# A change to a kernel

A Trainium2 kernel in raw Bass. Each change is traced through the code before it is run; then its result is given, and at the end why.

## The inputs

From the reference program:

~~~python
D_MODEL = 1024
BATCH = 1
SEQ = 256
DEPTH = 2
N_MIXERS = 2
N_A = (DEPTH + 1) // N_MIXERS
N_B = DEPTH // N_MIXERS
S5_WIDTH = D_MODEL
S5_GROUP = 16
S5_GROUPS = S5_WIDTH // S5_GROUP
S5_STATE = 64
S5_CHUNK = 128
S5_DT_MIN = 1e-3
S5_DT_MAX = 1e-1
N_HEADS = 8
HEAD_DIM = D_MODEL // N_HEADS
ATTN_WIDTH = N_HEADS * HEAD_DIM
MOBA_BLOCK = 256
MOBA_TOPK = 3
Q_BLOCK = 128
ROPE_THETA = 500000.0
ROT_DIM = HEAD_DIM // 4
D_FF = 2816
MACARON_WEIGHT = 0.5
EPS = 1e-6
GRID_W = 64
HEAD_DIM_2 = 64
ROPE_THETA_2 = 10000.0
NEG_INF = -1e30
A_HEADS = 8
A_KV_HEADS = 2
B_HEADS = 8
B_BRANCHES = ((128, 1), (512, 4), (2048, 16))
NUM_BUCKETS = 32
REL_MAX_DISTANCE = 1024
C_HEADS = 16
C_Q_RANK = 256
C_KV_RANK = 128
C_NOPE_DIM = 64
C_ROPE_DIM = 32
C_V_DIM = 64
D_FF_2 = 4 * D_MODEL
A_Q_W = A_HEADS * HEAD_DIM_2
A_KV_W = A_KV_HEADS * HEAD_DIM_2
B_W = B_HEADS * HEAD_DIM_2
AB_IN_W = A_Q_W + 2 * A_KV_W + 3 * B_W
AB_OUT_IN = A_Q_W + B_W
C_QK_DIM = C_NOPE_DIM + C_ROPE_DIM
def setup_inputs(seed=0):
    out = dict(first_inputs(seed))
    for name, value in second_inputs(seed + 1).items():
        if name != "x":
            out[name + "_2"] = value
    return out
def setup_inputs(seed=0):
    import zlib
    import numpy as np
    out = dict(_drawn_inputs(seed))
    spreads = {}
    factors = {'ffn_norm': 3.06,
     'mix_norm': 4.856,
     's5_a_re': 8.0,
     'moba_q_norm': 8.0,
     'moba_k_norm': 8.0,
     'norm_mix_g_2': 7.587,
     'norm_mlp_g_2': 2.716,
     'a_q_norm_g_2': 8.0,
     'a_k_norm_g_2': 8.0,
     'rel_bias_2': 3.854,
     'c_q_norm_g_2': 8.0,
     'c_kv_norm_g_2': 8.0,
     'final_norm_g_2': 2.713}
    for name, (base, spread) in spreads.items():
        noise = np.random.default_rng([zlib.crc32(name.encode()), seed]).standard_normal(out[name].shape)
        drawn = base * np.exp(spread * noise) if base else spread * noise
        out[name] = __import__('jax').numpy.asarray(drawn.astype(out[name].dtype))
    for name, factor in factors.items():
        out[name] = (out[name] * factor).astype(out[name].dtype)
    return out
~~~

## The kernel

This version passes the check below. Parts that the changes do not touch are left out, as marked.

~~~python
from contextlib import ExitStack
import numpy as np
import concourse.bass as bass
from concourse import mybir
ALU = mybir.AluOpType
ACT = mybir.ActivationFunctionType
AX = mybir.AxisListType
F32 = mybir.dt.float32
F32R = mybir.dt.float32r
BF16 = mybir.dt.bfloat16
P = 128
T = 256
TT = T // P
D = 1024
KT = D // P
CH = 2048
EPS = 1e-6
NSLOT = 3
NROW = 3
FFN_IT = 2816 // (2 * P)
MLP_IT = 4096 // (2 * P)
BODY = 6
NP_S5 = 32
NC = T // 2
NEG = -1e30
AB_ORDER = (0, 3, 1, 4, 2, 5, 6, 7, 8)
PI = 3.1415925
STAGES = [("ffn0", 3 * FFN_IT), ("s5", 12), ("ffn1", 3 * FFN_IT), ("ffn2", 3 * FFN_IT), ("moba", 16),
          ("ffn3", 3 * FFN_IT), ("ab", 13), ("mlp0", 2 * MLP_IT), ("mla", 9), ("mlp1", 2 * MLP_IT)]
FIRST = {}
N_CHUNKS = 0
# ... lines 32 to 34 left out
NORM_OF = {name: k for k, (name, _) in enumerate(STAGES)}
BEFORE = {}
# ... lines 37 to 42 left out
N_NORMS = len(STAGES) + 1
C_GAIN = 0
C_SD = C_GAIN + N_NORMS * KT
C_A = C_SD + KT
C_ID = C_A + 3 * NP_S5
C_RM = C_ID + P
C_RC = C_RM + 2 * TT * 16
C_RA = C_RC + 2 * TT * 16
C_END = C_RA + 2 * TT * 32
G_MQ, G_MK, G_AQ, G_AK, G_CQ, G_CKV, G_END = 0, 128, 256, 320, 384, 640, 768
def build(nc, wstream, xT, params, tgain, s5b, s5c, causal, onehot, logn, relb, out, scratch):
    ctx = ExitStack()
    sems = {}
    def S(name):
        if name not in sems:
            sems[name] = ctx.enter_context(nc.semaphore(name))
        return sems[name]
    at = [16512]
    def sb(name, shape, dt=F32, where=None):
        size = (2 if dt == BF16 else 4) * int(np.prod(shape[1:]))
        off = at[0] if where is None else where
        if where is None:
            at[0] += (size + 31) // 32 * 32
        return nc.alloc_sbuf_tensor_at(name, shape, dt, offset=off)
    with ctx:
        raw = sb("raw", [P, NSLOT, CH])
        whi = sb("whi", [P, NSLOT, CH], F32R)
        wlo = sb("wlo", [P, NSLOT, CH], F32R)
        h = sb("h", [P, KT, T])
        at[0] += 448
        xhi = sb("xhi", [P, KT, T], F32R)
        xlo = sb("xlo", [P, KT, T], F32R)
        gs = sb("gs", [P, 2, T])
        us = sb("us", [P, 2, T])
        at[0] += 32
        hid_at = at[0]
        hhi = sb("hhi", [P, 2, 2, T], F32R)
        hlo = sb("hlo", [P, 2, 2, T], F32R)
        sq_at = at[0]
        sq = sb("sq", [P, KT, T])
        hhi2 = sb("hhi2", [P, 2, T], F32R, where=sq_at + 4096)
        hlo2 = sb("hlo2", [P, 2, T], F32R, where=sq_at + 6144)
        par = sb("par", [P, C_END])
        ones = sb("ones", [P, P])
        power = sb("power", [P, 3])
        rstd = sb("rstd", [P, T])
        rtok = sb("rtok", [P, TT])
        base_r = at[0]
        Ec = sb("Ec", [P, NP_S5, NC])
        Es = sb("Es", [P, NP_S5, NC])
        BT = sb("BT", [P, 32, P])
        CL = sb("CL", [P, 2, 2, NP_S5, 32])
        K0 = sb("K0", [P, KT, P])
        lb_at = at[0]
        LB = sb("LB", [P, 2, 2, NP_S5, 32])
        assert at[0] <= nc.sbuf_usable_end, at[0]
        bt_at = base_r + 2 * 4 * NP_S5 * NC
        etmp = sb("etmp", [P, NP_S5, 64], where=bt_at)
# ... lines 101 to 103 left out
        UNIT = 2 * 2 * NC * 4
        places = [lb_at + n * UNIT for n in range(8)] + [hid_at + n * UNIT for n in range(4)]
        t1, t2, gst, p1, p2 = [[sb(f"{name}_{b}", [P, 2, 2, NC], where=places.pop(0)) for b in range(n)]
                               for name, n in (("t1", 2), ("t2", 2), ("gst", 2), ("p1", 3), ("p2", 2))]
        assert at[0] <= nc.sbuf_usable_end, at[0]
        at[0] = base_r
        at[0] += 64
        yhi = sb("yhi", [P, KT, T], F32R)
        ylo = sb("ylo", [P, KT, T], F32R)
        qT_at = at[0]
        qT = sb("qT", [P, 16, T])
        kT_at = at[0]
        kT = sb("kT", [P, 16, T])
        vtok = sb("vtok", [P, TT, D])
# ... lines 118 to 121 left out
        trr = [sb(f"trr{b}", [P, TT, 4]) for b in range(NROW)]
        krp = sb("krp", [P, TT, 96])
        mx = [sb(f"mx{b}", [P, TT]) for b in range(2)]
        nmx = [sb(f"nmx{b}", [P, TT]) for b in range(2)]
        rs = [sb(f"rs{b}", [P, TT]) for b in range(2)]
        rinv = [sb(f"rinv{b}", [P, TT]) for b in range(2)]
        lg_at = at[0]
        lg = [sb(f"lg{b}", [P, TT, T]) for b in range(2)]
        pm = [sb(f"pm{b}", [P, TT, T]) for b in range(2)]
        pT = [sb(f"pT{b}", [P, TT, T]) for b in range(2)]
        assert at[0] <= nc.sbuf_usable_end, at[0]
        qtok = sb("qtok", [P, TT, 8, 96], where=lg_at)
        cqhi = sb("cqhi", [P, 2, T], F32R, where=lg_at + 6144)
# ... lines 135 to 144 left out
        ps = ctx.enter_context(nc.psum_tensor("ps", [P, 8, 512], F32))
        block = ctx.enter_context(nc.Block())
        ident = par[:, C_ID:C_ID + P]
        def gain(k, j):
            return par[:, C_GAIN + k * KT + j:C_GAIN + k * KT + j + 1]
        def rope(c, n):
            v = par[:, c:c + 2 * TT * n].rearrange("p (a t n) -> p a t n", a=2, t=TT)
            return v[:, 0], v[:, 1]
        def at_iter(base, per, i):
            return base if i is None else i * per + base
        whi_b = [whi[:, s, :].rearrange("p (k m) -> p k m", k=KT) for s in range(NSLOT)]
        wlo_b = [wlo[:, s, :].rearrange("p (k m) -> p k m", k=KT) for s in range(NSLOT)]
        whi_d = [whi[:, s, :].rearrange("p (f m) -> p f m", f=2) for s in range(NSLOT)]
        wlo_d = [wlo[:, s, :].rearrange("p (f m) -> p f m", f=2) for s in range(NSLOT)]
        def hid_hi(b):
            return hhi2[:, :, :] if b == 2 else hhi[:, b, :, :]
        def hid_lo(b):
            return hlo2[:, :, :] if b == 2 else hlo[:, b, :, :]
        def bank2(b):
            return ps[:, b, :].rearrange("p (m t) -> p m t", m=2)
        def both(v):
            return v.unsqueeze(1).to_broadcast([P, 2, T])
        def half_bank(b, m):
            return ps[:, b, m * T:(m + 1) * T]
        names = ("dt", "x", "th", "k", "r", "s", "sh", "c", "mag", "lr", "li", "nr", "den", "cr", "ci",
                 "tA", "tB", "mag2", "e2c", "e2s")
        Q = {n: sm[:, i, :] for i, n in enumerate(names)}
# ... lines 172 to 174 left out
        def turn(e, g):
            return e[:, 2 * g:2 * g + 2, :].unsqueeze(2).to_broadcast([P, 2, 2, NC])
        def row(dst, W=256, norm=None, rope=None, v=None, dup=False, rev=False):
            return dict(dst=dst, W=W, norm=norm, rope=rope, v=v, dup=dup, rev=rev)
        def reversed_tiles(v):
            return v.rearrange("p m (t c) -> p (m t) c", t=TT)[:, :, ::-1]
        RM, RA, RC = (C_RM, 16), (C_RA, 32), (C_RC, 16)
        AB_ROWS = ([row(("q", 2 * q), norm=(4, 64, G_AQ), rope=(0, 4, 64, *RA)) for q in range(2)]
        + [row(("k", 0), W=128, norm=(2, 64, G_AK), rope=(0, 2, 64, *RA), v=(128, 128, 0), dup=True)]
        + [row(("q", 4 + 2 * q), rev=True) for q in range(2)] + [row(("k", 2 + 2 * q)) for q in range(2)]
        + [row(None, v=(0, 256, 128 + 256 * q)) for q in range(2)])
        TOK = {
# ... lines 187 to 199 left out
        HEADS = {
# ... lines 201 to 211 left out
        for hs in HEADS.values():
            for n, hd in enumerate(hs):
                hd["n_bias"] = sum(x["bias"] is not None for x in hs[:n])
        def n_keys(hd, t):
            return (t + 1) * P if hd["bias"] == "mask" else T
# ... lines 217 to 230 left out
        def tk_ready(st, c):
            if c["rope"]:
                return S(st + "_roped"), c["n_rope"] + 1
            if c["norm"]:
                return S(st + "_normed"), normed_upto(st, c)
            return S(st + "_tk"), 2 * c["n_dst"] + 2
        def evacuated(st, c):
            if c["v"]:
                return S(st + "_evac"), sum(x["v"] is not None for x in TOK[st][:c["q"] + 1])
            return S(st + "_tk"), 2 * c["n_dst"] + 2
        def normed_upto(st, c):
            return sum(TT * x["norm"][0] for x in TOK[st][:c["q"] + 1] if x["norm"])
        def token_major(k):
            return k < len(STAGES) and STAGES[k][0] in TOK
        def roots_upto(k):
            return sum(not token_major(n) for n in range(k + 1))
        @block.sync
        def _(sp):
            def load(n, i, slot):
                if i is not None or n >= NSLOT:
                    sp.wait_ge(S("wlo_ready"), at_iter(n - NSLOT + 1, NSLOT, i))
                src = wstream[n] if i is None else wstream[bass.ds(i * NSLOT + n, 1)].rearrange("o p c -> (o p) c")
                sp.dma_start(raw[:, slot, :], src).then_inc(S(f"raw_landed{slot}"), 16)
            load(0, None, 0)
# ... lines 255 to 269 left out
        def _(pool):
            n_chain = [0]
            def chain(ins):
                n_chain[0] += 1
                ins.then_inc(S("pool_chain"), 1)
                pool.wait_ge(S("pool_chain"), n_chain[0])
            def norm_scale(k):
                for b in range(4):
                    pool.wait_ge(S("squared"), 4 * k + b + 1)
                    if b:
                        chain(pool.tensor_tensor(sq[:, 0:2, :], sq[:, 0:2, :], sq[:, 2 * b:2 * b + 2, :], ALU.add))
                    else:
                        chain(pool.tensor_tensor(sq[:, 0, :], sq[:, 0, :], power[:, 2:3].to_broadcast([P, T]), ALU.add))
                pool.tensor_tensor(sq[:, 0, :], sq[:, 0, :], sq[:, 1, :], ALU.add).then_inc(S("ss_summed"), 1)
                if token_major(k):
                    pool.wait_ge(S("ms_copied"), [n for n in range(k + 1) if token_major(n)].index(k) + 1)
                    pool.tensor_tensor(rtok[:, :], rtok[:, :], power[:, 0:1].to_broadcast([P, TT]), ALU.pow)\
                        .then_inc(S("rtok_ready"), 1)
            def token_rows(st):
                rows = [c for c in TOK[st] if c["dst"]]
                def roots(c):
                    b = c["n_dst"] % NROW
                    hn, w, _g = c["norm"]
                    pool.wait_ge(S(st + "_sq"), c["n_norm"] + 1)
                    ms = tred[b][:, :, 0:hn]
                    chain(pool.tensor_scalar(ms, ms, 1.0 / w, EPS, ALU.mult, ALU.add))
                    pool.tensor_tensor(trr[b][:, :, 0:hn], ms,
                                       power[:, 0:1].unsqueeze(2).to_broadcast([P, TT, hn]), ALU.pow)\
                        .then_inc(S(st + "_root"), 1)
# ... lines 299 to 315 left out
                for n, c in enumerate(rows):
                    follows_norm = n > 0 and rows[n - 1]["norm"]
                    if c["norm"] and not follows_norm:
                        roots(c)
                    if n + 1 < len(rows) and c["norm"] and rows[n + 1]["norm"]:
# ... lines 321 to 323 left out
            def normalise(st):
                for s in range(len(HEADS[st])):
                    b = s % 2
                    pool.wait_ge(S(st + "_exp"), 2 * s + 2)
                    chain(pool.tensor_tensor(rinv[b][:, :], rs[b][:, :], power[:, 1:2].to_broadcast([P, TT]), ALU.pow))
                    pool.tensor_tensor(pm[b][:, :, :], pm[b][:, :, :],
                                       rinv[b][:, :].unsqueeze(2).to_broadcast([P, TT, T]), ALU.mult)\
                        .then_inc(S(st + "_pn"), 1)
            pool.memset(ones[:, :], 1.0 / D).then_inc(S("ones_set"), 1)
            pool.memset(power[:, 2:3], EPS * D / P)
            pool.memset(power[:, 1:2], -1.0)
            chain(pool.memset(power[:, 0:1], -0.5))
            norm_scale(0)
            pool.dma_start(braw[:, :, :, :], s5b.rearrange("p (r q n) -> p r q n", r=2, q=NP_S5)).then_inc(S("b_loaded"), 16)
            chain(pool.memset(LB[:, :, :, :, :], 0.0))
            chain(pool.memset(CL[:, :, :, :, :], 0.0))
# ... lines 340 to 378 left out
            def times_lambda(dst_re, dst_im, re, im, op_re, op_im):
                for dst, x, y, op in ((dst_re, re, im, op_re), (dst_im, im, re, op_im)):
                    chain(pool.tensor_tensor(dst, x, lr, ALU.mult))
                    chain(pool.tensor_tensor(tmp, y, li, ALU.mult))
                    chain(pool.tensor_tensor(dst, dst, tmp, op))
# ... lines 384 to 390 left out
            def add_turned(g):
                a, o = t1[g % 2], t2[g % 2]
                pool.wait_ge(S("s5_t"), g + 1)
                pool.tensor_tensor(a[:, :, 0, :], a[:, :, 0, :], o[:, :, 1, :], ALU.add).then_inc(S("s5_a"), 1)
                pool.tensor_tensor(a[:, :, 1, :], a[:, :, 1, :], o[:, :, 0, :], ALU.subtract).then_inc(S("s5_a"), 1)
# ... lines 396 to 437 left out
        def _(pe):
            def mm(o, l, r, first, last):
                return pe.matmul(o, l, r, start=first, stop=last, skip_group_check=True)
            def mm3(o, lhi, llo, rhi, rlo, first, last):
                mm(o, lhi, rhi, first, False)
                mm(o, lhi, rlo, False, False)
                return mm(o, llo, rhi, False, last)
            def chunk_ready(n, i):
                pe.wait_ge(S("wlo_ready"), at_iter(n + 1, BODY, i))
            def proj(n, i, bank, operand=None, wait_k=None, first_k=0, stop_k=None):
                ohi, olo = operand or (xhi, xlo)
                slot = n % NSLOT
                chunk_ready(n, i)
                for m in range(2 if stop_k is None else 1):
                    for k in range(first_k if m == 0 else 0, stop_k or KT):
                        if m == 0 and wait_k:
                            pe.wait_ge(*wait_k(k))
                        w = slice(m * P, (m + 1) * P)
                        last = mm3(half_bank(bank, m), whi_b[slot][:, k, w], wlo_b[slot][:, k, w],
                                   ohi[:, k, :], olo[:, k, :], k == 0, k == KT - 1)
                if stop_k is None:
                    last.then_inc(S("w_used"), 1)
            def proj_first(n, bank, wait_k, operand=None):
                ohi, olo = operand or (xhi, xlo)
                slot = n % NSLOT
                chunk_ready(n, None)
                for k in range(KT):
                    pe.wait_ge(*wait_k(k))
                    for m in range(2):
                        w = slice(m * P, (m + 1) * P)
                        last = mm3(half_bank(bank, m), whi_b[slot][:, k, w], wlo_b[slot][:, k, w],
                                   ohi[:, k, :], olo[:, k, :], k == 0 and m == 0, k == KT - 1)
                last.then_inc(S("w_used"), 1)
            def proj_tok(n, bank, W, wait_k=None):
                slot = n % NSLOT
                chunk_ready(n, None)
                order = [(tt, k) for k in range(KT) for tt in range(TT)] if wait_k else \
                    [(tt, k) for tt in range(TT) for k in range(KT)]
                for tt, k in order:
                    if tt == 0 and wait_k:
                        pe.wait_ge(*wait_k(k))
                    t = slice(tt * P, (tt + 1) * P)
                    last = mm3(ps[:, bank, tt * 256:tt * 256 + W], xhi[:, k, t], xlo[:, k, t],
                               whi_b[slot][:, k, 0:W], wlo_b[slot][:, k, 0:W],
                               k == 0 and (tt == 0 or not wait_k), k == KT - 1)
                last.then_inc(S("w_used"), 1)
            def x_wait(k_norm):
                return lambda k: (S("xlo_ready"), KT * k_norm + k + 1)
            def stats(k, tok=False):
                pe.wait_ge(S("ss_summed"), k + 1)
                if k == 0:
                    pe.wait_ge(S("ones_set"), 1)
                if tok:
                    for tt in range(TT):
                        last = mm(ps[:, 7, tt:tt + 1], sq[:, 0, tt * P:(tt + 1) * P], ones[:, 0:1], True, True)
                else:
                    last = mm(ps[:, 7, 0:T], ones[:, :], sq[:, 0, :], True, True)
                last.then_inc(S("ss_done"), 1)
            def down(st, n, i0, i, b, first=False, final=False):
                chunk_ready(n, i)
                slot = n % NSLOT
                per = 2 if st.startswith("ffn") else 3
                pe.wait_ge(S("hidden_lo_ready"), at_iter(BEFORE[st]["hlo"] + i0 + 1, per, i))
                for dt in range(KT):
                    for f in range(2):
                        w = slice(dt * P, (dt + 1) * P)
                        last = mm3(half_bank(dt // 2, dt % 2), whi_d[slot][:, f, w], wlo_d[slot][:, f, w],
                                   hid_hi(b)[:, f, :], hid_lo(b)[:, f, :], first and f == 0 and dt % 2 == 0,
                                   final and f == 1)
                    if final and dt % 2 == 1 and dt < KT - 1:
                        last.then_inc(S("acc_done"), 1)
                last.then_inc(S("w_used"), 1)
            def start_stage(k):
                if k == 0:
                    pe.wait_ge(S("ones_set"), 1)
                else:
                    pe.wait_ge(S("h_ready"), 4 * k)
            def ffn(st):
                F, k = FIRST[st], NORM_OF[st]
                proj_first(F, 4, x_wait(k))
                start_stage(k)
                proj(F + 1, None, 5)
                stats(k)
                def body(i):
                    for u in range(2):
                        b, n = (1 + u) % 2, F + 2 + 3 * u
                        proj(n, i, 4 + 2 * b)
                        if u == 0 and i is None:
                            pe.wait_ge(S("root_ready"), roots_upto(k))
                        proj(n + 1, i, 5 + 2 * b)
                        down(st, n + 2, u, i, u, first=u == 0 and i is None)
                body(None)
                with pe.Fori(1, (FFN_IT - 1) // 2) as i:
                    body(i)
                down(st, F + 3 * FFN_IT - 1, FFN_IT - 1, None, (FFN_IT - 1) % 2, final=True)
            def mlp(st):
                F, k = FIRST[st], NORM_OF[st]
                proj_first(F, 4, x_wait(k))
                stats(k)
                start_stage(k)
                def body(i):
                    for u in range(3):
                        n = F + 1 + 2 * u
                        proj(n, i, 4 + (1 + u) % 3)
                        down(st, n + 1, u, i, u, first=u == 0 and i is None)
                body(None)
                with pe.Fori(1, (MLP_IT - 1) // 3) as i:
                    body(i)
                down(st, F + 2 * MLP_IT - 1, MLP_IT - 1, None, (MLP_IT - 1) % 3, final=True)
            def s5():
                F, k = FIRST["s5"], NORM_OF["s5"]
                def turn_B(f):
                    if f >= 4:
                        pe.wait_ge(S("s5_bt"), f - 3)
                    r, i = f // 4, f // 2 % 2
                    for jj in range(4):
                        j = 4 * (f % 2) + jj
                        last = pe.transpose(ps[:, f % 4, jj * P:(jj + 1) * P],
                                            LB[:, r, i, 4 * j:4 * j + 4, :].rearrange("p a b -> p (a b)"), ident)
                    last.then_inc(S("s5_bT"), 1)
                proj_first(F, 4, x_wait(k))
                start_stage(k)
                pe.wait_ge(S("s5_prepared"), 1)
                pe.wait_ge(S("par_loaded"), 16)
                for f in range(4):
                    turn_B(f)
                stats(k)
                proj(F + 1, None, 5)
                for f in range(4, 8):
                    turn_B(f)
                proj(F + 2, None, 6)
                pe.wait_ge(S("s5_bt"), 5)
                for pr in range(NP_S5):
                    j, r = pr // 4, pr % 4
                    for ri in range(2):
                        last = pe.matmul(ps[32 * r:32 * r + 32, 0, 32 * j:32 * j + 32], LB[:, ri, 1, pr, :],
                                         CL[:, ri, 0, pr, :], start=ri == 0, stop=ri == 1, skip_group_check=True)
                last.then_inc(S("s5_bT"), 1)
                pe.wait_ge(S("root_ready"), roots_upto(k))
                proj(F + 3, None, 7)
                pe.wait_ge(S("s5_k0"), 4)
                pe.wait_ge(S("s5_bt"), 8)
                def drive(g):
                    if g < 3:
                        pe.wait_ge(S("s5_u"), (1, 2, 4)[g])
                    else:
                        pe.wait_ge(S("s5_t"), g - 2)
                    j = g // 2
                    for rr in range(2):
                        rows = slice(32 * (2 * (g % 2) + rr), 32 * (2 * (g % 2) + rr) + 32)
                        for ri in range(2):
                            for i in range(2):
                                last = pe.matmul(ps[:, 2 + 2 * (g % 3) + rr, ri * NC:(ri + 1) * NC],
                                                 BT[rows, 16 * ri + 8 * i + j, :], sq[rows, j, i:T:2],
                                                 start=i == 0, stop=i == 1, skip_group_check=True)
                    last.then_inc(S("s5_v"), 1)
                def read_out(g):
                    j = g // 2
                    if g % 2 == 0:
                        if j >= 2:
                            pe.wait_ge(S("s5_yd"), j - 1)
                        mm(ps[:, j % 2, 0:T:2], K0[:, j, :], sq[:, j, 0:T:2], True, False)
                    pe.wait_ge(S("s5_h"), 2 * g + 2)
                    for rr in range(2):
                        r = 2 * (g % 2) + rr
                        rows = slice(32 * r, 32 * r + 32)
                        for ri in range(2):
                            mm(ps[rows, j % 2, 2:T:2], CL[:, ri, 1, 4 * j + r, :],
                               p1[g % 3][:, rr, ri, 0:NC - 1], False, ri == 1)
                        for ri in range(2):
                            last = mm(ps[rows, j % 2, 1:T:2], CL[:, ri, 0, 4 * j + r, :],
                                      p1[g % 3][:, rr, ri, :], False, ri == 1)
                    last.then_inc(S("s5_y"), 1)
                for g in range(3):
# ... lines 612 to 617 left out
                for q in range(1, 4):
                    proj(F + 4 + q, None, 4 + q)
                proj_first(F + 8, 0, lambda k: (S("s5_ylo"), k // 2 + 1), operand=(yhi, ylo))
                for q in range(1, 4):
                    proj(F + 8 + q, None, q, operand=(yhi, ylo))
            def transposes(st, c):
                n = c["n_dst"]
                b, bank = n % NROW, 2 + n % 2
                pe.wait_ge(*tk_ready(st, c))
                if n >= 2:
                    pe.wait_ge(S(st + "_rowT"), n - 1)
                src = tsq[b] if c["dup"] else tk[b]
                for m in range(2):
                    for t in range(TT):
                        if c["dst"][0] == "ckv" and m == 1:
                            o, x = ps[0:96, bank, T + t * P:T + (t + 1) * P], krp[:, t, :]
                        else:
                            o, x = ps[:, bank, m * T + t * P:m * T + (t + 1) * P], src[:, t, m * P:(m + 1) * P]
                        last = pe.transpose(o, x, ident)
                last.then_inc(S(st + "_rowt"), 1)
            def project_rows(st):
                F, k = FIRST[st], NORM_OF[st]
                rows = TOK[st]
                waiting = []
                for c in rows:
                    q = c["q"]
                    if q >= 3:
                        pe.wait_ge(*evacuated(st, rows[q - 3]))
                    proj_tok(F + q, 4 + q % 3, c["W"] + (c["v"][1] if c["v"] and c["dst"] else 0),
                             wait_k=x_wait(k) if q == 0 else None)
                    if q == 0:
                        start_stage(k)
                        stats(k, tok=True)
                        if st == "ab":
                            dilated_rows()
                    if len(waiting) == NROW or (waiting and not c["dst"]):
                        transposes(st, waiting.pop(0))
                    if c["dst"]:
                        waiting.append(c)
                for c in waiting[:1] if st == "mla" else waiting:
                    transposes(st, c)
            def attention(st, o_banks):
                F, hs = FIRST[st], HEADS[st]
                n = len(hs)
                FO = F + len(TOK[st]) + (3 if st == "mla" else 0)
                def head_ready(k):
                    return S(st + "_olo"), k + 1
                def turn(s):
                    pe.wait_ge(S(st + "_pn"), s + 1)
                    if s >= 2:
                        pe.wait_ge(S(st + "_ptc"), s - 1)
                    for kt in range(TT):
                        for t in range(TT):
                            if n_keys(hs[s], t) <= kt * P:
                                continue
                            last = pe.transpose(ps[:, 2 + s % 2, kt * T + t * P:kt * T + (t + 1) * P],
                                                pm[s % 2][:, t, kt * P:(kt + 1) * P], ident)
                    last.then_inc(S(st + "_pt"), 1)
                def pv(s):
                    hd = hs[s]
                    pe.wait_ge(S(st + "_ptc"), s + 1)
                    if hd["tile"] >= 2:
                        pe.wait_ge(S(st + "_olo"), hd["tile"] - 1)
                    for kt in range(TT):
                        q0 = kt * P if hd["bias"] == "mask" else 0
                        o = ps[hd["row"]:hd["row"] + hd["dv"], 4 + hd["tile"] % 2, q0:T]
                        last = pe.matmul(o, vtok[:, kt, hd["v"]:hd["v"] + hd["dv"]], pT[s % 2][:, kt, q0:T],
                                         start=kt == 0, stop=kt == TT - 1, skip_group_check=True)
                    last.then_inc(S(st + "_pv"), 1)
                def scores(s):
                    hd = hs[s]
                    if s >= 2:
                        pe.wait_ge(S(st + "_exp"), 2 * (s - 1))
                    for t in range(TT):
                        w = n_keys(hd, t)
                        last = pe.matmul(ps[:, s % 2, t * T:t * T + w], hd["q"][:, t * P:(t + 1) * P], hd["k"][:, 0:w],
                                         start=True, stop=True, skip_group_check=True)
                    last.then_inc(S(st + "_sc"), 1)
                if st == "mla":
# ... lines 697 to 700 left out
                else:
                    pe.wait_ge(S(st + "_rowT"), sum(c["dst"] is not None for c in TOK[st]))
                    pe.wait_ge(S(st + "_evac"), sum(c["v"] is not None for c in TOK[st]))
                    if st == "ab":
                        pe.wait_ge(S("bvec_ready"), 1)
                for s in range(n + 3):
# ... lines 707 to 712 left out
                    if s >= n and s < n + 2:
                        k0, k1 = ((0, 4), (4, 6))[s - n]
                        proj(FO, None, o_banks[0], operand=(yhi, ylo), wait_k=head_ready, first_k=k0, stop_k=k1)
                for q in range(4):
                    proj(FO + q, None, o_banks[q], operand=(yhi, ylo), wait_k=head_ready if q == 0 else None,
                         first_k=6 if q == 0 else 0)
            def dilated_rows():
                pe.wait_ge(S("rb_loaded"), 48)
                pe.matmul(ps[0:8, 1, :], rb[:, :], oh[:, :], start=True, stop=True).then_inc(S("bvec_sum"), 1)
            def mla_up():
                F = FIRST["mla"] + 2
# ... lines 724 to 759 left out
                def keys():
                    chunk_ready(F + 2, None)
                    slot = (F + 2) % NSLOT
                    for m in range(8):
                        w = slice(m * P, (m + 1) * P)
                        last = mm3(half_bank(4 + m // 2, m % 2), whi[:, slot, w], wlo[:, slot, w],
                                   ckhi[:, :], cklo[:, :], True, True)
                        if m % 2 == 1:
                            last.then_inc(S("mla_kn"), 1)
                def values(tt):
                    slot = (F + 2) % NSLOT
                    pe.wait_ge(S("mla_qtok"), 2 * (2 + tt) + 2)
                    t = slice(tt * P, (tt + 1) * P)
                    for half in range(2):
                        c = slice(1024 + 512 * half, 1536 + 512 * half)
                        last = mm3(ps[:, 2 * tt + half, :], ckhi[:, t], cklo[:, t], whi[:, slot, c],
                                   wlo[:, slot, c], True, True)
                        last.then_inc(S("mla_v") if (tt, half) != (1, 1) else S("w_used"), 1)
                up(0)
# ... lines 779 to 805 left out
            for n, j in enumerate((0, 1, 6, 7)):
                if j == 6:
                    pe.wait_ge(S("final_sq"), 4)
                last = mm(ps[:, 7, 0:T], ones[:, :], sq[:, j, :], n == 0, n == 3)
            last.then_inc(S("ss_done"), 1)
        @block.scalar
        def _(act):
            def split_hi(n, i=None):
                slot = n % NSLOT
                act.wait_ge(S(f"raw_landed{slot}"), at_iter(16 * (n // NSLOT + 1), 16 * BODY // NSLOT, i))
                if i is not None or n >= NSLOT:
                    act.wait_ge(S("w_used"), at_iter(n - NSLOT + 1, BODY, i))
                act.copy(whi[:, slot, :], raw[:, slot, :]).then_inc(S("whi_ready"), 1)
# ... lines 819 to 831 left out
            def out_projection(st, F):
                for q in range(3):
                    split_hi(F + q + 2)
                x_high(NORM_OF[st] + 1, before_last=lambda: split_hi(F + 5))
            def root(k):
                act.wait_ge(S("ss_done"), k + 1)
                if token_major(k):
                    act.copy(rtok[:, :], ps[:, 7, 0:TT]).then_inc(S("ms_copied"), 1)
                else:
                    act.activation(rstd[:, :], ps[:, 7, 0:T], ACT.Sqrt).then_inc(S("root_ready"), 1)
            def silu(st, i0, i):
                act.wait_ge(S("gate_scaled"), at_iter(BEFORE[st]["gs"] + i0 + 1, 2, i))
                act.activation(gs[:, :, :], gs[:, :, :], ACT.Silu).then_inc(S("gate_activated"), 1)
            def hidden(st, i0, i, b, per, n_old):
                act.wait_ge(S("hidden_ready"), at_iter(BEFORE[st]["hid"] + i0 + 1, per, i))
                if n_old is not None:
                    act.wait_ge(S("w_used"), at_iter(n_old + 1, BODY, i))
                act.copy(hid_hi(b), us[:, :, :]).then_inc(S("hidden_hi_ready"), 1)
            def ffn(st):
                F = FIRST[st]
                split_hi(F + 2)
                root(NORM_OF[st])
                split_hi(F + 3)
                silu(st, 0, None)
                hidden(st, 0, None, 0, 2, None)
                with act.Fori(0, (FFN_IT - 1) // 2) as i:
                    for u in range(2):
                        c = F + 2 + 3 * u
                        split_hi(c + 2, i)
                        split_hi(c + 3, i)
                        silu(st, 1 + u, i)
                        hidden(st, 1 + u, i, (1 + u) % 2, 2, F + 3 * (1 + u) - 2)
                        split_hi(c + 4, i)
                split_hi(F + 3 * FFN_IT + 1)
                x_high(NORM_OF[st] + 1)
            def mlp(st):
                F = FIRST[st]
# ... lines 869 to 880 left out
            def s5_angles():
                act.wait_ge(S("par_loaded"), 16)
                act.activation(Q["dt"], log_dt, ACT.Exp).then_inc(S("s5_dt"), 1)
                act.wait_ge(S("s5_x"), 1)
                act.activation(Q["mag"], Q["x"], ACT.Exp).then_inc(S("s5_mag"), 1)
                act.wait_ge(S("s5_red"), 1)
                act.activation(Q["s"], Q["r"], ACT.Sin).then_inc(S("s5_sin"), 1)
                act.activation(Q["sh"], Q["r"], ACT.Sin, scale=0.5).then_inc(S("s5_sin"), 1)
            def s5():
                F, k = FIRST["s5"], NORM_OF["s5"]
                def copy_B(f):
                    act.wait_ge(S("s5_bT"), f + 1)
                    act.copy(BT[:, 4 * f:4 * f + 4, :], ps[:, f % 4, :].rearrange("p (a b) -> p a b", a=4))\
                        .then_inc(S("s5_bt"), 1)
# ... lines 895 to 922 left out
            def project_rows(st):
                F, k = FIRST[st], NORM_OF[st]
                waiting = []
                def evacuate(c):
                    q, bank = c["q"], 4 + c["q"] % 3
                    act.wait_ge(S("w_used"), F + q + 1)
                    if q == 0:
# ... lines 930 to 952 left out
                def turned(c):
# ... lines 954 to 957 left out
                    if kind in "qk":
# ... lines 959 to 962 left out
                        else:
                            act.copy(dst, bank2(bank)).then_inc(S(st + "_rowT"), 1)
                    elif kind == "cq":
                        act.copy(cqhi[:, :, :], bank2(bank)).then_inc(S("mla_cqhi"), 1)
                    else:
                        act.copy(ckhi[:, :], half_bank(bank, 0)).then_inc(S("mla_ckhi"), 1)
                        act.copy(kT[64:96, 0, :], half_bank(bank, 1)[64:96]).then_inc(S("mla_kr"), 1)
                for q, c in enumerate(TOK[st]):
                    split_hi(F + q + 2)
                    if q == 0:
                        root(k)
                    if st == "mla" and q == 1:
                        turned(waiting.pop(0))
                    evacuate(c)
                    if len(waiting) == NROW or (waiting and not c["dst"]):
                        turned(waiting.pop(0))
                    if c["dst"]:
                        waiting.append(c)
                if st == "mla":
                    split_hi(F + 4)
                for c in waiting:
                    turned(c)
            def attention(st):
# ... lines 986 to 1023 left out
            def mla_up():
                F = FIRST["mla"] + 2
                def queries(u):
                    for tt in range(TT):
                        if tt == 1 and u % 2 == 1:
                            act.wait_ge(S("w_used"), F + u // 2 + 1)
                        else:
                            act.wait_ge(S("mla_up"), 3 * (u // 2) + 2 * (u % 2) + tt + 1)
                        if u >= 2 and tt == 0:
                            act.wait_ge(S("mla_qt"), 2 * (u - 1))
                        act.copy(qtok[:, tt, 4 * (u % 2):4 * (u % 2) + 4, :],
                                 ps[:, 2 * (u % 2) + tt, 0:384].rearrange("p (h d) -> p h d", h=4))\
                            .then_inc(S("mla_qtok"), 1)
                def turned_unit(u):
                    for m in range(2):
                        act.wait_ge(S("mla_qt"), 2 * u + m + 1)
                        act.copy(qT[0:96, 4 * u + 2 * m:4 * u + 2 * m + 2, :], bank2(4 + 2 * (u % 2) + m)[0:96])\
                            .then_inc(S("mla_qTc"), 1)
# ... lines 1042 to 1081 left out
        def _(dve):
            n_chain = [0]
            def chain(ins):
                n_chain[0] += 1
                ins.then_inc(S("dve_chain"), 1)
                dve.wait_ge(S("dve_chain"), n_chain[0])
            def split_lo(n, i=None):
                slot = n % NSLOT
                dve.wait_ge(S("whi_ready"), at_iter(n + 1, BODY, i))
                dve.tensor_tensor(wlo[:, slot, :], raw[:, slot, :], whi[:, slot, :], ALU.subtract)\
                    .then_inc(S("wlo_ready"), 1)
            def x_low(k, j):
                dve.wait_ge(S("xhi_ready"), KT * k + j + 1)
                dve.scalar_tensor_tensor(out=xlo[:, j, :], in0=h[:, j, :], scalar=gain(k, j), in1=xhi[:, j, :],
                                         op0=ALU.mult, op1=ALU.subtract).then_inc(S("xlo_ready"), 1)
# ... lines 1097 to 1110 left out
            def inverse_root(k):
                n = roots_upto(k)
                dve.wait_ge(S("root_ready"), n)
                dve.reciprocal(rstd[:, :], rstd[:, :]).then_inc(S("rstd_ready"), 1)
                dve.wait_ge(S("rstd_ready"), n)
            def gate(st, i0, i, b, n_gate):
                dve.wait_ge(S("w_used"), at_iter(n_gate + 1, BODY, i))
                if i0 > 0:
                    dve.wait_ge(S("hidden_ready"), at_iter(BEFORE[st]["hid"] + i0, 2, i))
                dve.tensor_tensor(gs[:, :, :], bank2(4 + 2 * b), both(rstd[:, :]), ALU.mult)\
                    .then_inc(S("gate_scaled"), 1)
# ... lines 1122 to 1137 left out
            def acc_landed(st, n):
                return lambda b: (S("acc_done"), BEFORE[st]["acc"] + b + 1) if b < 3 else (S("w_used"), n)
            def ffn(st):
                F, k = FIRST[st], NORM_OF[st]
                split_lo(F + 2)
                inverse_root(k)
                gate(st, 0, None, 0, F)
                split_lo(F + 3)
                hidden(st, 0, None, 0, 2, F + 1)
                with dve.Fori(0, (FFN_IT - 1) // 2) as i:
                    for u in range(2):
                        c = F + 2 + 3 * u
                        split_lo(c + 2, i)
                        gate(st, 1 + u, i, (1 + u) % 2, c)
                        split_lo(c + 3, i)
                        hidden(st, 1 + u, i, (1 + u) % 2, 2, c + 1)
                        split_lo(c + 4, i)
                n = F + 3 * FFN_IT
                advance(k + 1, 0.5, range(4), acc_landed(st, n), lambda b: split_lo(n + 1) if b == 1 else None)
# ... lines 1157 to 1169 left out
            def out_projection(st, F, banks):
                advance(NORM_OF[st] + 1, 1.0, banks, lambda b: (S("w_used"), F + b + 1),
                        before=lambda b: split_lo(F + b + 2))
            def s5_coefficients():
                TT_, TS = dve.tensor_tensor, dve.tensor_scalar
# ... lines 1175 to 1217 left out
                def turn_back(g):
                    b = g % 2
                    dve.wait_ge(S("s5_v"), g + 1)
                    if g >= 2:
                        dve.wait_ge(S("s5_scan"), 4 * (g - 1))
                        dve.wait_ge(S("s5_a"), 2 * (g - 1))
                    v = ps[:, 2 + 2 * (g % 3):4 + 2 * (g % 3), 0:2 * NC].rearrange("p r (i c) -> p r i c", i=2)
                    dve.tensor_tensor(t1[b][:, :, :, :], v, turn(Ec, g), ALU.mult)
                    dve.tensor_tensor(t2[b][:, :, :, :], v, turn(Es, g), ALU.mult).then_inc(S("s5_t"), 1)
                def skip(j):
                    dve.wait_ge(S("s5_y"), 2 * j + 2)
                    dve.scalar_tensor_tensor(out=sq[:, j, :], in0=sq[:, j, :], scalar=par[:, C_SD + j:C_SD + j + 1],
                                             in1=half_bank(j % 2, 0), op0=ALU.mult, op1=ALU.add)\
                        .then_inc(S("s5_yd"), 1)
                def gelu_low(j):
                    dve.wait_ge(S("s5_ghi"), j + 1)
                    dve.tensor_tensor(xlo[:, j, :], sq[:, j, :], xhi[:, j, :], ALU.subtract).then_inc(S("s5_glo"), 1)
# ... lines 1235 to 1272 left out
            def project_rows(st):
                F, k = FIRST[st], NORM_OF[st]
                for q, c in enumerate(TOK[st]):
                    split_lo(F + q + 2)
                    if st == "ab" and q == 0:
                        dve.wait_ge(S("bvec_sum"), 1)
                        dve.wait_ge(S("rb_loaded"), 48)
                        dve.tensor_tensor(bvec[:, :], ps[0:8, 1, :], lgn[:, :], ALU.add).then_inc(S("bvec_ready"), 1)
                    if not c["norm"]:
                        continue
                    if st == "mla" and q == 1:
                        dve.wait_ge(S("mla_cqhi"), 1)
                        dve.tensor_tensor(cqlo[:, :, :], bank2(2), cqhi[:, :, :], ALU.subtract)\
                            .then_inc(S("mla_cqlo"), 1)
                    hn, w, g = c["norm"]
                    b = c["n_dst"] % NROW
                    if c["n_norm"] == 0 and st == "moba":
                        dve.wait_ge(S("tg_loaded"), 16)
                    dve.wait_ge(S(st + "_root"), c["n_norm"] + 1)
                    dve.wait_ge(S(st + "_tk"), 2 * c["n_dst"] + 2)
                    for t in range(TT):
                        for hd in range(hn):
                            x = tk[b][:, t, hd * w:(hd + 1) * w]
                            dve.scalar_tensor_tensor(out=x, in0=x, scalar=trr[b][:, t, hd:hd + 1], in1=tg[:, g:g + w],
                                                     op0=ALU.mult, op1=ALU.mult).then_inc(S(st + "_normed"), 1)
# ... lines 1298 to 1339 left out
            def mla_up():
                F = FIRST["mla"] + 2
# ... lines 1342 to 1395 left out
def by_feature(w, cols):
    k, n = w.shape
    return w.reshape(k // P, P, n // cols, cols).transpose(2, 1, 0, 3).reshape(n // cols, P, -1)
def by_rows(w):
    f, d = w.shape
    return w.reshape(f // (2 * P), 2, P, d).transpose(0, 2, 1, 3).reshape(f // (2 * P), P, 2 * d)
def widened(c):
    out = np.zeros(c.shape[:2] + (CH,), np.float32)
    out[:, :, :c.shape[2]] = c
    return out
def interleaved(ups, down):
    out = []
    for i in range(len(down) + 1):
        if i < len(down):
            out += [u[i] for u in ups]
        if i > 0:
            out.append(down[i - 1])
    return np.stack(out)
def rope_table(pos, theta, dim):
    inv = theta ** (-np.arange(0, dim, 2, dtype=np.float32) / np.float32(dim))
    return pos.astype(np.float32)[:, None] * inv.astype(np.float32)[None, :]
def token_table(ang):
    both_ = np.stack([np.cos(ang), np.sin(ang)]).astype(np.float32)
    return both_.reshape(2, TT, P, -1).transpose(2, 0, 1, 3).reshape(P, -1)
def buckets():
    d = np.arange(-(T - 1), T)
    n = np.abs(d)
    nf = np.maximum(n, 1).astype(np.float32)
    large = 8 + (np.log(nf / 8) / np.float32(np.log(1024 / 8)) * 8).astype(np.int32)
    b = np.where(d > 0, 16, 0) + np.where(n < 8, n, np.minimum(large, 15))
    count = (n <= 64).astype(int) + ((n % 4 == 0) & (n <= 256)) + ((n % 16 == 0) & (n <= 1024))
    return b, count
def kernel(**inputs):
# ... lines 1429 to 1431 left out
    def swiglu(l, s):
        return interleaved([by_feature(a["ffn_w_gate"][l, s], 256), by_feature(a["ffn_w_up"][l, s], 256)],
                           by_rows(a["ffn_w_down"][l, s]))
    def mlp(l):
        return interleaved([by_feature(a["mlp_w1_2"][l], 256)], by_rows(a["mlp_w2_2"][l]))
# ... lines 1437 to 1454 left out
    def states(x):
        return x.reshape(NP_S5, 2, 64).transpose(1, 2, 0).reshape(P, NP_S5)
# ... lines 1457 to 1479 left out
    args = [nc.dram_tensor("in_" + n, v.shape, F32, kind="ExternalInput").ap() for n, v in arrays.items()]
    out = nc.dram_tensor("out_hT", (D, T), F32, kind="ExternalOutput").ap()
    scratch = nc.dram_tensor("bias_rows", (8, 512), F32, kind="Internal").ap()
# ... lines 1483 to 1486 left out
~~~

## The check

Each version is built for the chip and then run in the instruction-level simulator with its race detector on. The run must end, and the outputs must be finite and agree with the reference within bounds. A version can fail by a data race, a semaphore race, a deadlock, NaN or inf, wrong values, a read of memory that it has not written, or a refusal by the build. The simulator fills memory that was never written with NaN and refuses most reads of bytes that still belong to an earlier tile.

## Change 1, to the kernel above

~~~diff
--- before.py
+++ after.py
@@ -64,17 +64,19 @@
         if where is None:
             at[0] += (size + 31) // 32 * 32
         return nc.alloc_sbuf_tensor_at(name, shape, dt, offset=off)
+    def moving_at():
+        at[0] += (stationary_at[0] + 448 - at[0]) % 512
     with ctx:
         raw = sb("raw", [P, NSLOT, CH])
+        stationary_at = [at[0]]
         whi = sb("whi", [P, NSLOT, CH], F32R)
         wlo = sb("wlo", [P, NSLOT, CH], F32R)
         h = sb("h", [P, KT, T])
-        at[0] += 448
+        moving_at()
         xhi = sb("xhi", [P, KT, T], F32R)
         xlo = sb("xlo", [P, KT, T], F32R)
         gs = sb("gs", [P, 2, T])
         us = sb("us", [P, 2, T])
-        at[0] += 32
         hid_at = at[0]
         hhi = sb("hhi", [P, 2, 2, T], F32R)
         hlo = sb("hlo", [P, 2, 2, T], F32R)
@@ -85,6 +87,7 @@
         par = sb("par", [P, C_END])
         ones = sb("ones", [P, P])
         power = sb("power", [P, 3])
+        zrow = sb("zrow", [1, 64], BF16)
         rstd = sb("rstd", [P, T])
         rtok = sb("rtok", [P, TT])
         base_r = at[0]
@@ -107,7 +110,7 @@
                                for name, n in (("t1", 2), ("t2", 2), ("gst", 2), ("p1", 3), ("p2", 2))]
         assert at[0] <= nc.sbuf_usable_end, at[0]
         at[0] = base_r
-        at[0] += 64
+        moving_at()
         yhi = sb("yhi", [P, KT, T], F32R)
         ylo = sb("ylo", [P, KT, T], F32R)
         qT_at = at[0]
@@ -125,6 +128,7 @@
         nmx = [sb(f"nmx{b}", [P, TT]) for b in range(2)]
         rs = [sb(f"rs{b}", [P, TT]) for b in range(2)]
         rinv = [sb(f"rinv{b}", [P, TT]) for b in range(2)]
+        moving_at()
         lg_at = at[0]
         lg = [sb(f"lg{b}", [P, TT, T]) for b in range(2)]
         pm = [sb(f"pm{b}", [P, TT, T]) for b in range(2)]
@@ -330,6 +334,7 @@
                                        rinv[b][:, :].unsqueeze(2).to_broadcast([P, TT, T]), ALU.mult)\
                         .then_inc(S(st + "_pn"), 1)
             pool.memset(ones[:, :], 1.0 / D).then_inc(S("ones_set"), 1)
+            pool.memset(zrow[:, :], 0.0).then_inc(S("ones_set"), 1)
             pool.memset(power[:, 2:3], EPS * D / P)
             pool.memset(power[:, 1:2], -1.0)
             chain(pool.memset(power[:, 0:1], -0.5))
@@ -444,10 +449,14 @@
                 return mm(o, llo, rhi, False, last)
             def chunk_ready(n, i):
                 pe.wait_ge(S("wlo_ready"), at_iter(n + 1, BODY, i))
-            def proj(n, i, bank, operand=None, wait_k=None, first_k=0, stop_k=None):
+            def settle(bank):
+                mm(ps[0:32, bank, 0:64], zrow[0:1, 0:32], zrow[0:1, 0:64], True, True)
+            def proj(n, i, bank, operand=None, wait_k=None, first_k=0, stop_k=None, after_fp32=False):
                 ohi, olo = operand or (xhi, xlo)
                 slot = n % NSLOT
                 chunk_ready(n, i)
+                if after_fp32:
+                    settle(bank)
                 for m in range(2 if stop_k is None else 1):
                     for k in range(first_k if m == 0 else 0, stop_k or KT):
                         if m == 0 and wait_k:
@@ -468,9 +477,11 @@
                         last = mm3(half_bank(bank, m), whi_b[slot][:, k, w], wlo_b[slot][:, k, w],
                                    ohi[:, k, :], olo[:, k, :], k == 0 and m == 0, k == KT - 1)
                 last.then_inc(S("w_used"), 1)
-            def proj_tok(n, bank, W, wait_k=None):
+            def proj_tok(n, bank, W, wait_k=None, after_fp32=False):
                 slot = n % NSLOT
                 chunk_ready(n, None)
+                if after_fp32:
+                    settle(bank)
                 order = [(tt, k) for k in range(KT) for tt in range(TT)] if wait_k else \
                     [(tt, k) for tt in range(TT) for k in range(KT)]
                 for tt, k in order:
@@ -486,7 +497,7 @@
             def stats(k, tok=False):
                 pe.wait_ge(S("ss_summed"), k + 1)
                 if k == 0:
-                    pe.wait_ge(S("ones_set"), 1)
+                    pe.wait_ge(S("ones_set"), 2)
                 if tok:
                     for tt in range(TT):
                         last = mm(ps[:, 7, tt:tt + 1], sq[:, 0, tt * P:(tt + 1) * P], ones[:, 0:1], True, True)
@@ -509,7 +520,7 @@
                 last.then_inc(S("w_used"), 1)
             def start_stage(k):
                 if k == 0:
-                    pe.wait_ge(S("ones_set"), 1)
+                    pe.wait_ge(S("ones_set"), 2)
                 else:
                     pe.wait_ge(S("h_ready"), 4 * k)
             def ffn(st):
@@ -521,7 +532,7 @@
                 def body(i):
                     for u in range(2):
                         b, n = (1 + u) % 2, F + 2 + 3 * u
-                        proj(n, i, 4 + 2 * b)
+                        proj(n, i, 4 + 2 * b, after_fp32=u == 0 and i is None)
                         if u == 0 and i is None:
                             pe.wait_ge(S("root_ready"), roots_upto(k))
                         proj(n + 1, i, 5 + 2 * b)
@@ -538,7 +549,7 @@
                 def body(i):
                     for u in range(3):
                         n = F + 1 + 2 * u
-                        proj(n, i, 4 + (1 + u) % 3)
+                        proj(n, i, 4 + (1 + u) % 3, after_fp32=u == 0 and i is None)
                         down(st, n + 1, u, i, u, first=u == 0 and i is None)
                 body(None)
                 with pe.Fori(1, (MLP_IT - 1) // 3) as i:
@@ -562,10 +573,10 @@
                 for f in range(4):
                     turn_B(f)
                 stats(k)
-                proj(F + 1, None, 5)
+                proj(F + 1, None, 5, after_fp32=True)
                 for f in range(4, 8):
                     turn_B(f)
-                proj(F + 2, None, 6)
+                proj(F + 2, None, 6, after_fp32=True)
                 pe.wait_ge(S("s5_bt"), 5)
                 for pr in range(NP_S5):
                     j, r = pr // 4, pr % 4
@@ -574,7 +585,7 @@
                                          CL[:, ri, 0, pr, :], start=ri == 0, stop=ri == 1, skip_group_check=True)
                 last.then_inc(S("s5_bT"), 1)
                 pe.wait_ge(S("root_ready"), roots_upto(k))
-                proj(F + 3, None, 7)
+                proj(F + 3, None, 7, after_fp32=True)
                 pe.wait_ge(S("s5_k0"), 4)
                 pe.wait_ge(S("s5_bt"), 8)
                 def drive(g):
@@ -638,20 +649,23 @@
             def project_rows(st):
                 F, k = FIRST[st], NORM_OF[st]
                 rows = TOK[st]
-                waiting = []
+                waiting, after_fp32 = [], False
                 for c in rows:
                     q = c["q"]
                     if q >= 3:
                         pe.wait_ge(*evacuated(st, rows[q - 3]))
                     proj_tok(F + q, 4 + q % 3, c["W"] + (c["v"][1] if c["v"] and c["dst"] else 0),
-                             wait_k=x_wait(k) if q == 0 else None)
+                             wait_k=x_wait(k) if q == 0 else None, after_fp32=after_fp32)
+                    after_fp32 = False
                     if q == 0:
+                        after_fp32 = True
                         start_stage(k)
                         stats(k, tok=True)
                         if st == "ab":
                             dilated_rows()
                     if len(waiting) == NROW or (waiting and not c["dst"]):
                         transposes(st, waiting.pop(0))
+                        after_fp32 = True
                     if c["dst"]:
                         waiting.append(c)
                 for c in waiting[:1] if st == "mla" else waiting:
~~~

### Trace

**Step 1. Hunks in order.**
- `moving_at()` is added. It pads `at[0]` to 448 mod 512 relative to `stationary_at`, the address of `whi`. It replaces `+= 448` before `xhi`, and the `+= 32` before `hid_at` goes.
- `zrow` [1,64] BF16 is added after `power`.
- The `+= 64` before `yhi` becomes `moving_at()`, and a new `moving_at()` stands before `lg_at`.
- Pool: `memset(zrow)` with a second increment of `ones_set`.
- PE: `settle(bank)` writes `ps[0:32, bank, 0:64]` from `zrow`. `proj` and `proj_tok` gain `after_fp32`.
- PE waits on `ones_set` go from 1 to 2 in `stats` and `start_stage`.
- Callers: ffn bank 6 (first trip), mlp bank 5 (first trip), s5 banks 5, 6 and 7, `project_rows` banks 4 to 6.

**Step 2. Addresses up to `base_r`.** `raw` runs from 16512 for 24576 bytes, so `stationary_at` = 41088. `whi` ends at 65664, `wlo` at 90240 and `h` at 98432. The pad is (41536 - 98432) mod 512 = 448, as before, so `xhi` stays at 98880. `xlo` ends at 115264 and `us` at 119360, which is `hid_at` (32 lower than before). `hhi` and `hlo` end at 127552 = `sq_at`, and `sq` ends at 135744. `C_END` = 576, so `par` ends at 138048, `ones` at 138560, `power` at 138592, `zrow` at 138720, `rstd` at 139744 and `rtok` at 139776. `base_r` is 139776 against 139680 before, a growth of 96 bytes.

**Step 3. Does an overlay placed by `where=` slide onto another buffer?** `hhi2` and `hlo2` follow `sq_at`. The four units at `hid_at + n*UNIT` cover 4*2048 = 8192 bytes and stop exactly at 127552 = `sq_at`, so the dropped 32 bytes expose nothing. The eight units at `lb_at` cover 16384 bytes, the size of `LB`. All of these are relative and move together.

**Step 4. First arena space.** `Ec` and `Es` end at 172544, `BT` at 188928, `CL` at 205312, `K0` at 209408 and `LB` at 225792. 224 KiB is 229376, which leaves 3584 bytes. Lines 101 to 103 are left out; the neighbouring visible line places `etmp` with `where`. The old kernel needed at least 225696 here, and only 96 bytes are added. No printed line puts the limit inside that gap.

**Step 5. Second arena space.** From 139776 the pad is (41536 - 139776) mod 512 = 64, the constant it replaces. `yhi` is at 139840, `ylo` ends at 156224, `qT` at 172608, `kT` at 188992 and `vtok` at 197184. Lines 118 to 121 are left out; they hold at least `tk`, `tsq` and `tred`. From there to `lg_at` the printed sizes are `trr` 96, `krp` 768 and eight 32-byte pieces, 256. `lg`, `pm` and `pT` take 12288. The printed total is 210592, leaving 18784 bytes for the unseen rows and a pad below 512. Three rows each of `tk` and `tsq`, if 2048 bytes apiece, take 12288, and a `tg` of 768 floats takes 3072. That leaves about 3 KiB. The total cannot be fixed exactly because lines are missing, but nothing printed exceeds the limit.

**Step 6. Does `yhi`, live at the end of s5, meet s5 data differently?** s5 projects with `operand=(yhi, ylo)`, which lie over `Ec` and 64 bytes of `Es`. Their distance from `base_r` was 64 and is 64 still, so the overlap is byte for byte the same and the same semaphores order it. Only `lg` and what follows shift relative to the s5 arena. Their first users come in moba, after ffn1 and ffn2, each entered through `h_ready`. The overlays in lines 135 to 144 are left out; those seen are expressed from `lg_at`.

**Step 7. Who writes `zrow` before its first read?** Pool issues the `ones` memset and then the `zrow` memset, each with +1. The value 2 needs both, so it does not matter which Q7 core finishes first. PE's first settle is in `ffn("ffn0")`: `proj_first`, then `start_stage(0)` waits `ones_set` 2, then `proj(F + 1)` without settle, `stats`, then `proj(F + 2, bank 6, after_fp32=True)`. The read is ordered. No tile below `base_r` covers 138592 to 138720, so the zeros persist. Neither printed wait keeps the value 1.

**Step 8. Operand legality.** The operands are lhsT [1,32] and rhs [1,64], both bf16, starting at partition 0. The output is [32,64] fp32 in PSUM at partition 0: 256 bytes, inside one bank. The 4-byte write rule is met. Memset of a [1,64] SBUF tile on Pool is legal, and 0*0 gives a finite zero.

**Step 9. Does settle destroy a partial sum?** It starts a group, and the Trainium skill's PSUM page says that this clears `has_written` over the whole bank on the written quadrant. In `proj`, m=0 k=0 starts again and overwrites, then m=1 k=0 starts too. `first_k` is 0 at every settled call, so none resumes a half-built sum. In `proj_tok`, settled calls have q >= 1 and `wait_k` None, so both halves start. Down sums sit in banks 0 to 3 and no settle touches them.

**Step 10. Does settle write a bank that is still being read?** It stands after `chunk_ready`, directly before the first matmul of the same bank, with no wait between them when `wait_k` is None.
- ffn: bank 6; `stats` is in bank 7, so the root read is untouched.
- mlp: bank 5, after `start_stage`.
- s5: bank 7 is preceded by `root_ready`, after which ACT has read the statistics; banks 5 and 6 come after `start_stage`.
- `project_rows`: q=1 uses bank 5 and q=2 bank 6, both past `h_ready`. q=3 uses bank 4 after `evacuated(st, rows[0])`. A middle trip, q=5, uses bank 6 after `rows[2]`; the last ab row, q=8, uses bank 6 after `rows[5]`. Transposes use banks 2 and 3.

**Step 11. Completion and row tiles.** Settle has no increment. Later consumers wait on `w_used` from the last matmul of the projection; the TensorE page says that matmuls complete in program order, which covers it. The PSUM page warns of two different row tiles in one bank at once. Settle uses the lowest row group and the next matmul uses all rows, overlapping that group, so they are not independent tiles of one tiling mode. Settle occurs only with `i is None`, so no `Fori` count changes, and `w_used` is never incremented by it.

**Step 12. Weighing.** No printed line yields a fault. The riskiest new access is the settle write into a projection bank, closed by `evacuated(...)`, `root_ready` or `h_ready` standing before it; the `zrow` read is closed by `ones_set` at 2. The residual risk is space or an overlay in the left-out allocation lines. The forecast is that the version passes.

Verdict before the run: it passes the check (chance of passing: 88 in 100).

### Result

The version passed the check. It also gave the right result on a Trainium2 chip.

## Why change 1 passed

A near version failed with a data race:

~~~text
PsumBankConflict: PSUM bank conflict (core 0): Activation READ(ps) and the earlier PE WRITE(ps) both use PSUM bank 7, partitions 0-31, and nothing orders them: the earlier instruction is PE instruction #98 and engine Activation is only synchronized with PE instructions through #97.
Prior Instruction I-1137 :  PE Matmult out=[dt.float32@ps_set+3840:[[4096, 32], [1, 64]]] in=[dt.bfloat16@zrow_65_set:[[64, 1], [1, 64]], dt.bfloat16@zrow_65_set:[[64, 1], [1, 32]]] start_tensor_calc=True stop_tensor_calc=True tile_size=(32, 32) tile_position=(0, 0) 
[cut]
~~~

From that version to this one (the hunks that bear on the fault; one other is left out):

~~~diff
--- before.py
+++ after.py
@@ -450,8 +450,12 @@
             def chunk_ready(n, i):
                 pe.wait_ge(S("wlo_ready"), at_iter(n + 1, BODY, i))
-            def proj(n, i, bank, operand=None, wait_k=None, first_k=0, stop_k=None):
+            def settle(bank):
+                mm(ps[0:32, bank, 0:64], zrow[0:1, 0:32], zrow[0:1, 0:64], True, True)
+            def proj(n, i, bank, operand=None, wait_k=None, first_k=0, stop_k=None, after_fp32=False):
                 ohi, olo = operand or (xhi, xlo)
                 slot = n % NSLOT
                 chunk_ready(n, i)
+                if after_fp32:
+                    settle(bank)
                 for m in range(2 if stop_k is None else 1):
                     for k in range(first_k if m == 0 else 0, stop_k or KT):
@@ -474,7 +478,9 @@
                                    ohi[:, k, :], olo[:, k, :], k == 0 and m == 0, k == KT - 1)
                 last.then_inc(S("w_used"), 1)
-            def proj_tok(n, bank, W, wait_k=None):
+            def proj_tok(n, bank, W, wait_k=None, after_fp32=False):
                 slot = n % NSLOT
                 chunk_ready(n, None)
+                if after_fp32:
+                    settle(bank)
                 order = [(tt, k) for k in range(KT) for tt in range(TT)] if wait_k else \
                     [(tt, k) for tt in range(TT) for k in range(KT)]
@@ -499,6 +505,4 @@
                     last = mm(ps[:, 7, 0:T], ones[:, :], sq[:, 0, :], True, True)
                 last.then_inc(S("ss_done"), 1)
-            def settle():
-                mm(ps[0:32, 7, T:T + 64], zrow[0:1, 0:32], zrow[0:1, 0:64], True, True)
             def down(st, n, i0, i, b, first=False, final=False):
                 chunk_ready(n, i)
@@ -526,11 +530,8 @@
                 proj(F + 1, None, 5)
                 stats(k)
-                settle()
                 def body(i):
                     for u in range(2):
                         b, n = (1 + u) % 2, F + 2 + 3 * u
-                        if u == 0 and i is not None:
-                            settle()
-                        proj(n, i, 4 + 2 * b)
+                        proj(n, i, 4 + 2 * b, after_fp32=u == 0 and i is None)
                         if u == 0 and i is None:
                             pe.wait_ge(S("root_ready"), roots_upto(k))
@@ -546,11 +547,8 @@
                 stats(k)
                 start_stage(k)
-                settle()
                 def body(i):
                     for u in range(3):
                         n = F + 1 + 2 * u
-                        if u == 0 and i is not None:
-                            settle()
-                        proj(n, i, 4 + (1 + u) % 3)
+                        proj(n, i, 4 + (1 + u) % 3, after_fp32=u == 0 and i is None)
                         down(st, n + 1, u, i, u, first=u == 0 and i is None)
                 body(None)
@@ -576,10 +574,8 @@
                     turn_B(f)
                 stats(k)
-                settle()
-                proj(F + 1, None, 5)
+                proj(F + 1, None, 5, after_fp32=True)
                 for f in range(4, 8):
                     turn_B(f)
-                settle()
-                proj(F + 2, None, 6)
+                proj(F + 2, None, 6, after_fp32=True)
                 pe.wait_ge(S("s5_bt"), 5)
                 for pr in range(NP_S5):
@@ -590,6 +586,5 @@
                 last.then_inc(S("s5_bT"), 1)
                 pe.wait_ge(S("root_ready"), roots_upto(k))
-                settle()
-                proj(F + 3, None, 7)
+                proj(F + 3, None, 7, after_fp32=True)
                 pe.wait_ge(S("s5_k0"), 4)
                 pe.wait_ge(S("s5_bt"), 8)
@@ -661,14 +656,15 @@
                         pe.wait_ge(*evacuated(st, rows[q - 3]))
                     proj_tok(F + q, 4 + q % 3, c["W"] + (c["v"][1] if c["v"] and c["dst"] else 0),
-                             wait_k=x_wait(k) if q == 0 else None)
+                             wait_k=x_wait(k) if q == 0 else None, after_fp32=after_fp32)
+                    after_fp32 = False
                     if q == 0:
+                        after_fp32 = True
                         start_stage(k)
                         stats(k, tok=True)
                         if st == "ab":
                             dilated_rows()
-                        settle()
                     if len(waiting) == NROW or (waiting and not c["dst"]):
                         transposes(st, waiting.pop(0))
-                        settle()
+                        after_fp32 = True
                     if c["dst"]:
                         waiting.append(c)
~~~

The easiest break was `settle`, a PE write with no increment, landing in a bank another engine still reads. The near version wrote `ps[0:32, 7, T:T + 64]` straight after `stats(k)`. ACT waits only for `ss_done` from the stats matmul, then `root` reads `ps[:, 7, 0:T]`.

The message's offset 3840 is 7*512 + 256, and its operand is `zrow`. In ffn0, 48 matmuls of `proj_first`, 48 of `proj(F + 1)` and one of `stats` make 97, so #98 is likely that first `settle()` and the ACT read likely `root`'s. The columns are disjoint, but the PSUM page and the message both state the rule by bank and partitions: accesses by two engines must be ordered.

Now `settle(bank)` writes the bank that the next projection starts anyway, so the waits that free that bank also cover it. In ffn the settle is in bank 6, and bank 7 is first rewritten by `proj(n + 1, ...)` after `root_ready`. The one settle still in bank 7, in s5 before `proj(F + 3, None, 7, after_fp32=True)`, stands behind `pe.wait_ge(S("root_ready"), roots_upto(k))`. The row projections settle in banks 4 to 6, behind `start_stage` or `evacuated(...)`. The start flag loses nothing, since each following half starts again, and `ones_set` at 2 orders the zero fill.

The trace in hindsight. The forecast was right. Step 10 decided it: it checks the bank of each settle and names `root_ready` for bank 7.

Step 10 is false where it lists "q=2 bank 6" and "q=3 uses bank 4 after `evacuated(st, rows[0])`" among settled calls. In ab the first transposes run after the q=3 projection, so settles come at q=1 and q=4 to 8, not at q=2 or 3. Step 3 is false in "The four units at `hid_at + n*UNIT`" as cover: 11 tiles are taken from 12 places, so three units, 6144 bytes, end at 125504. Neither changes the outcome.

The other byte sums recount correctly. Steps 4 and 5 left space open and step 6 the unseen overlays; the pass settles both. Step 10's `h_ready` rests partly on the left-out `advance`. The correct chip run supports step 11 on this kernel only.

To carry over. When a dummy matmul is added, check every other engine that reads or writes any column of its PSUM bank in those partitions, and find what orders that access and the new write: for an earlier access, for example, a PE wait that covers it and stands between the two, for a later one, for example, that engine's wait on this matmul or a later one.
